# A change to a kernel

A Trainium2 kernel in raw Bass. Each change is traced through the code before it is run; then its result is given, and at the end why.

## The inputs

From the reference program:

~~~python
D_MODEL = 1024
BATCH = 1
SEQ = 512
DEPTH = 2
N_MIXERS = 2
N_RWKV = (DEPTH + 1) // 2
N_CONV = DEPTH // 2
RWKV_HEAD = 64
RWKV_HEADS = D_MODEL // RWKV_HEAD
D_DECAY_LORA = 64
D_AAA_LORA = 64
D_GATE_LORA = 128
N_LERP = 6
LNX_EPS = RWKV_HEAD * 1e-5
CONV_WIDTH = 31
CONV_LN_EPS = 1e-5
N_GROUPS = 4
EXPERTS_PER_GROUP = 8
N_EXPERTS = N_GROUPS * EXPERTS_PER_GROUP
TOP_K = 2
D_EXPERT = D_MODEL // 4
RMS_EPS = 1e-6
kernel_name = "hybrid_rwkv7_conformer_hmoe"
_drawn_inputs = setup_inputs
def setup_inputs(seed: int = 0) -> dict:
    key = jax.random.key(seed)
    ks = iter(jax.random.split(key, 64))
    D, f = D_MODEL, jnp.float32
    def nrm(shape, scale):
        return jax.random.normal(next(ks), shape, f) * scale
    def unif(shape, lo, hi):
        return jax.random.uniform(next(ks), shape, f, lo, hi)
    n_idx = jnp.arange(D, dtype=f) / (D - 1)
    w0_base = -7.0 + 5.0 * n_idx ** 0.9 + 0.5
    inp = {}
    inp["x"] = nrm((BATCH, SEQ, D), 1.0)
    inp["norm1_g"] = 1.0 + nrm((DEPTH, D), 0.02)
    inp["norm2_g"] = 1.0 + nrm((DEPTH, D), 0.02)
    inp["final_g"] = 1.0 + nrm((D,), 0.02)
    R = N_RWKV
    inp["rwkv_mu"] = unif((R, N_LERP, D), 0.0, 1.0)
    inp["rwkv_w_rkv"] = nrm((R, 3, D, D), D ** -0.5)
    inp["rwkv_w0"] = w0_base[None] + nrm((R, D), 0.1)
    inp["rwkv_w1"] = nrm((R, D, D_DECAY_LORA), D ** -0.5)
    inp["rwkv_w2"] = nrm((R, D_DECAY_LORA, D), 0.1 * D_DECAY_LORA ** -0.5)
    inp["rwkv_a0"] = nrm((R, D), 0.1)
    inp["rwkv_a1"] = nrm((R, D, D_AAA_LORA), D ** -0.5)
    inp["rwkv_a2"] = nrm((R, D_AAA_LORA, D), 0.1 * D_AAA_LORA ** -0.5)
    inp["rwkv_g1"] = nrm((R, D, D_GATE_LORA), D ** -0.5)
    inp["rwkv_g2"] = nrm((R, D_GATE_LORA, D), D_GATE_LORA ** -0.5)
    inp["rwkv_k_k"] = 0.85 + nrm((R, D), 0.02)
    inp["rwkv_k_a"] = 1.0 + nrm((R, D), 0.02)
    inp["rwkv_r_k"] = -0.04 + nrm((R, RWKV_HEADS, RWKV_HEAD), 0.02)
    inp["rwkv_ln_g"] = 1.0 + nrm((R, D), 0.02)
    inp["rwkv_ln_b"] = nrm((R, D), 0.02)
    inp["rwkv_w_o"] = nrm((R, D, D), D ** -0.5)
    Cn = N_CONV
    inp["conv_w_pw1"] = nrm((Cn, D, 2 * D), D ** -0.5)
    inp["conv_b_pw1"] = nrm((Cn, 2 * D), 0.02)
    inp["conv_w_dw"] = nrm((Cn, CONV_WIDTH, D), CONV_WIDTH ** -0.5)
    inp["conv_b_dw"] = nrm((Cn, D), 0.02)
    inp["conv_ln_g"] = 1.0 + nrm((Cn, D), 0.02)
    inp["conv_ln_b"] = nrm((Cn, D), 0.02)
    inp["conv_w_pw2"] = nrm((Cn, D, D), D ** -0.5)
    inp["conv_b_pw2"] = nrm((Cn, D), 0.02)
    inp["moe_w_group"] = nrm((DEPTH, D, N_GROUPS), D ** -0.5)
    inp["moe_b_group"] = nrm((DEPTH, N_GROUPS), 0.01)
    inp["moe_w_expert"] = nrm((DEPTH, D, N_EXPERTS), D ** -0.5)
    inp["moe_b_expert"] = nrm((DEPTH, N_EXPERTS), 0.01)
    inp["moe_w_gate"] = nrm((DEPTH, N_EXPERTS, D, D_EXPERT), D ** -0.5)
    inp["moe_w_up"] = nrm((DEPTH, N_EXPERTS, D, D_EXPERT), D ** -0.5)
    inp["moe_w_down"] = nrm((DEPTH, N_EXPERTS, D_EXPERT, D), D_EXPERT ** -0.5)
    return inp
def setup_inputs(seed=0):
    import zlib
    import numpy as np
    out = dict(_drawn_inputs(seed))
    spreads = {}
    factors = {'final_g': 3.004,
     'rwkv_w1': 3.97,
     'rwkv_w2': 3.971,
     'conv_b_pw1': 2.74,
     'conv_ln_b': 2.846,
     'conv_b_pw2': 3.231,
     'moe_b_expert': 2.922}
    for name, (base, spread) in spreads.items():
        noise = np.random.default_rng([zlib.crc32(name.encode()), seed]).standard_normal(out[name].shape)
        drawn = base * np.exp(spread * noise) if base else spread * noise
        out[name] = __import__('jax').numpy.asarray(drawn.astype(out[name].dtype))
    for name, factor in factors.items():
        out[name] = (out[name] * factor).astype(out[name].dtype)
    return out
~~~

## The kernel

This version passes the check below. Parts that the changes do not touch are left out, as marked.

~~~python
import numpy as np
import concourse.bass as bass
from concourse import mybir
from contextlib import ExitStack
D = 1024
T = 512
DEPTH = 2
P = 128
TT = T // P
C = D // P
N_EXP = 32
N_GRP = 4
# ... lines 13 to 26 left out
    def take(self, *shape, parts=P):
        n = 1
        for s in shape:
            n *= s
        v = self.tensor[0:parts, self.at:self.at + n]
        self.at += n
        assert self.at <= self.tensor.shape[1], (self.at, self.tensor.shape)
        if len(shape) == 2:
            v = v.rearrange("p (a b) -> p a b", b=shape[1])
        if len(shape) == 3:
            v = v.rearrange("p (a b c) -> p a b c", b=shape[1], c=shape[2])
        return v
class Steps:
    def __init__(self, sem, n=0):
        self.sem, self.n = sem, n
# ... lines 42 to 47 left out
        self.made, self.sem, self.at, self.per_trip = made, sem, at, per_trip
    def by(self, trip):
        return self.per_trip * trip + self.at
    def now(self):
        assert self.made[0] % self.per_trip == self.at - 1, self.at
        self.made[0] += 1
        return self.sem
def signals(sem, n):
    made = [0]
    return [Signal(made, sem, i + 1, n) for i in range(n)]
class Turn:
    def __init__(self, sem, before):
        self.sem, self.before = sem, before
    def by(self, n):
        return self.before + n
def bass_hybrid_rwkv7_conformer_hmoe(nc, a, out):
# ... lines 64 to 69 left out
    AX = mybir.AxisListType
    ctx = ExitStack()
    with ctx:
        def sb(name, shape, dt=fp32):
            return ctx.enter_context(nc.sbuf_tensor(name, shape, dt))
        def sem(name):
            return ctx.enter_context(nc.semaphore(name))
# ... lines 77 to 79 left out
        earlier = sb("earlier", [P, P], bf16)
# ... lines 81 to 93 left out
        psum = ctx.enter_context(nc.psum_tensor("psum", [P, 8 * 512], fp32))
        bank = [psum[:, i * 512:(i + 1) * 512] for i in range(8)]
# ... lines 96 to 133 left out
        class Moe:
            def __init__(self, layer):
# ... lines 136 to 221 left out
                self.y_ready = sem("y_ready" + s)
# ... lines 223 to 265 left out
        def sp_moe_params(m, sp):
            i = m.layer
            with nc.allow_non_contiguous_dma("small router tables"):
                sp.dma_start(m.g_row, a["norm2_g"][i:i + 1, :].broadcast_to([P, D])).then_inc(m.params_in, 16)
# ... lines 270 to 273 left out
                sp.dma_start(m.b_route[:, 0:N_GRP],
                             a["moe_b_group"][i:i + 1, :].broadcast_to([P, N_GRP])).then_inc(m.params_in, 16)
                sp.dma_start(m.b_route[:, N_GRP:],
                             a["moe_b_expert"][i:i + 1, :].broadcast_to([P, N_EXP])).then_inc(m.params_in, 16)
# ... lines 278 to 310 left out
        def act_norm_rows(m, act, tile_ready, groups, g):
            first, end = groups[g]
            if g == 0:
                nc.scalar.preload_act_table_set("natural_log_exp_and_others")
            for t in range(first, end):
# ... lines 316 to 318 left out
                nc.scalar.activation(dump, h[:, t, :], ACT.Square, accum_out=m.ss[:, t:t + 1]).then_inc(m.squares.sem, 1)
            rstd = m.rstd[:, first:end]
# ... lines 321 to 337 left out
        def dve_norm(m, dve, tile_ready, groups):
# ... lines 339 to 348 left out
            for g, (first, end) in enumerate(groups):
                for t in range(first, end):
# ... lines 351 to 354 left out
                nc.vector.tensor_scalar(m.rstd[:, first:end], m.ss[:, first:end], 1.0 / D, RMS_EPS, ALU.mult,
# ... lines 356 to 402 left out
        def act_moe_norm(m, mixer, act):
            def square(t):
# ... lines 405 to 407 left out
                nc.scalar.activation(m.x[0], h[:, t, :], ACT.Square, accum_out=m.ss[:, t:t + 1]).then_inc(m.squares.sem, 1)
# ... lines 409 to 449 left out
        def dve_route(m, dve):
# ... lines 451 to 471 left out
            step(nc.vector.tensor_tensor(m.in_group, group_iota[:].unsqueeze(1).broadcast_to([P, TT, N_EXP]),
                                         m.gidx_f.unsqueeze(2).broadcast_to([P, TT, N_EXP]), ALU.is_equal))
# ... lines 474 to 482 left out
            for k in range(2):
                last = nc.vector.tensor_tensor(m.pick[:, :, k, :], expert_iota[:].unsqueeze(1).broadcast_to([P, TT, N_EXP]),
                                               m.eidx_f[:, :, k:k + 1].broadcast_to([P, TT, N_EXP]), ALU.is_equal)
# ... lines 486 to 488 left out
            step(nc.vector.tensor_tensor(m.gexp, m.logits[:, :, 0:N_GRP], m.gmax[:, :, 0:1].broadcast_to([P, TT, N_GRP]),
                                         ALU.subtract))
            step(nc.vector.tensor_tensor(m.ediff, m.emax[:, :, 1], m.emax[:, :, 0], ALU.subtract))
            assert st.n == GATES_SHIFTED
            rhs = m.route_rhs.rearrange("p (t k) n e -> p t k n e", k=2)
            nc.vector.tensor_tensor(rhs[:, :, :, 0, :], m.pick, token_low[:, 0:2].unsqueeze(1).unsqueeze(3)
                                    .broadcast_to([P, TT, 2, N_EXP]), ALU.mult)
            nc.vector.tensor_scalar(rhs[:, :, :, 1, :], m.pick, token_low[:, 2:3], None, ALU.mult)
            for n in range(2):
                last = nc.vector.tensor_tensor(rhs[:, :, :, 2 + n, :], m.pick, token_high[:, n, :].unsqueeze(2).unsqueeze(3)
                                               .broadcast_to([P, TT, 2, N_EXP]), ALU.mult)
# ... lines 500 to 506 left out
            summed = st.done(nc.vector.tensor_reduce(m.rank, m.ranked, AX.X, ALU.add))
            most = st.done(nc.vector.tensor_reduce(m.cmax, bank[3][:, TT * N_EXP:(TT + 1) * N_EXP], AX.X, ALU.max))
# ... lines 509 to 512 left out
            step(nc.vector.tensor_reduce(m.n_over, m.over, AX.X, ALU.add))
# ... lines 514 to 516 left out
            step(nc.vector.tensor_reduce(m.gsum, m.gexp, AX.X, ALU.add))
# ... lines 518 to 527 left out
        def pe_ranks(m, pe):
# ... lines 529 to 531 left out
            nc.tensor.matmul(bank[3][:, 0:TT * N_EXP], earlier[:], m.picks.rearrange("p t e -> p (t e)"), start=True,
                             stop=False, skip_group_check=True)
            nc.tensor.matmul(total, ones16[:], m.picks[:, TT - 1, :], start=False, stop=False, skip_group_check=True)
            for t in range(TT - 1):
                last = nc.tensor.matmul(bank[3][:, (t + 1) * N_EXP:(TT + 1) * N_EXP].rearrange("p (u e) -> p u e", e=N_EXP),
                                        ones16[:], m.picks[:, t:t + 1, :].broadcast_to([P, TT - t, N_EXP]), start=False,
                                        stop=(t == TT - 2), skip_group_check=True)
# ... lines 539 to 574 left out
        def pool_moe(m, pool):
# ... lines 576 to 578 left out
            pool.sem_inc(m.y_ready, FREE2)
# ... lines 580 to 595 left out
            with pool.Fori(0, rounds) as r:
# ... lines 597 to 606 left out
                def scatter(e):
                    pool.wait_ge(m.y_ready, N_EXP * r + (FREE2 + e + 1))
# ... lines 609 to 629 left out
        def pe_moe(m, pe):
# ... lines 631 to 633 left out
            with pe.Fori(0, rounds) as r:
# ... lines 635 to 661 left out
                def down(e):
                    j = e % RING
                    pe.wait_ge(m.zT_ready, N_EXP * r + (FREE1 + e + 1))
                    pe.wait_ge(m.y_ready, N_EXP * r + (e + 1))
# ... lines 666 to 687 left out
        def act_moe(m, act):
            rounds = load_rounds(m, act)
            with act.Fori(0, rounds) as r:
# ... lines 691 to 698 left out
                def take_y(e):
                    act.wait_ge(m.down_done, N_EXP * r + (FREE2 + e + 1))
                    act.wait_ge(m.y_free, N_EXP * r + (e + 1))
                    nc.scalar.copy(m.y[e % Y_RING], bank[6 + e % 2][:]).then_inc(m.y_ready, 1)
# ... lines 703 to 709 left out
        def dve_moe(m, dve):
            rounds = load_rounds(m, dve)
            with dve.Fori(0, rounds) as r:
                def take_rows(p):
                    dve.wait_ge(m.xT_in_psum, N_PAIRS * r + (p + 1))
                    flat = m.xT[p % 2].rearrange("p c s -> p (c s)")
                    nc.vector.tensor_copy(flat[:, 0:512], bank[0][:])
                    nc.vector.tensor_copy(flat[:, 512:1024], bank[1][:]).then_inc(m.xT_ready, 1)
# ... lines 718 to 746 left out
        CH = 64
        HD = 64
        NCH = T // CH
        CP = NCH // 2
        PAIRS = D // P
        DECAY = float(np.exp(-0.5))
        N_VEC = 8
        W0, A0, KK, KA, RK, LNG, LNB, KA1 = range(N_VEC)
        class Rwkv:
            def __init__(self):
                m = Arena(big)
                self.layer = 0
                self.hnT = m.take(C, T)
                self.xr, self.xk, self.xv = (m.take(C, T) for _ in range(3))
                yg_at = last_region
                self.yg = big[:, yg_at:].rearrange("p (q t) -> p q t", t=T)
                assert yg_at >= moe[0].dead_at_end
                self.w = m.take(3, C, P)
                self.w_lora = m.take(2, P)
                self.w_g2 = m.take(P)
                self.hid = m.take(2, T)
                self.vec = m.take(N_VEC, PAIRS)
# ... lines 769 to 774 stand in the diff
                self.mu = m.take(6, C)
                self.ss, self.rstd = m.take(TT), m.take(TT)
                self.keep = m.take(T)
                self.upper = m.take(CH)
                self.upper_incl = m.take(CH)
                self.u_in = m.take(CH)
                self.l_in, self.l_out = m.take(CH), m.take(CH)
                self.eye = m.take(CH)
                self.block16 = m.take(CH)
                self.tmp_mask = m.take(CH)
                self.heads = m.take(P)
                self.head_mean = m.take(P)
                tiles = m.at
                t = Arena(big, tiles)
                self.g_row = big[:, tiles + D:tiles + 2 * D]
                self.xx = big[:, tiles + 6 * D:tiles + 6 * D + C * T].rearrange("p (c t) -> p c t", t=T)
                self.xw = self.yg
                self.xa = big[:, tiles + 2 * D:tiles + 2 * D + C * T].rearrange("p (c t) -> p c t", t=T)
# ... lines 793 to 800 left out
                (self.ud, self.ld, self.lo_, self.mrb, self.lak, self.mrk, self.lv,
                 self.gi) = (lo.take(2, CP, CH) for _ in range(8))
                dead = Arena(big, hn_at)
                (self.att, self.btt, self.ktt, self.vt) = (dead.take(CP, P) for _ in range(4))
                self.dr, self.x1 = (dead.take(2, CP, 2 * CH) for _ in range(2))
                self.wz = self.dr
                (self.v1, self.u2, self.l2, self.u4, self.v2, self.l4) = (f.take(2, CP, CH) for _ in range(6))
# ... lines 808 to 811 left out
                self.st = f.take(NCH, HD)
                self.c1 = f.take(T)
                assert f.at <= yg_at
                self.yc = self.dr.rearrange("p h c t -> p (h c t)")[:, 0:T]
                self.y = self.dr.rearrange("p h c t -> p (h c t)")[:, T:2 * T]
                self.ysq = self.gi.rearrange("p b c t -> p (b c t)")
                self.yr = self.x1.rearrange("p h c t -> p (h c t)")[:, T:2 * T]
                self.wo = big[:, C * T:C * T + PAIRS * D].rearrange("p (q d) -> p q d", d=D)
                self.n_params = 2
                (self.squares, self.rstd_step, self.hn_ready, self.hnT_in_psum, self.hnT_ready) = norm_turns(0)
                (self.params_in, self.masks_ready, self.vec_in, self.vec_ready, self.lora_in,
                 self.w_in, self.lora2_in, self.g2_in, self.var_read, self.projected, self.s_ps, self.s_ready, self.pair_done,
                 self.wo_in, self.mix_ps, self.mixed) = (sem("rwkv_" + n) for n in (
                    "params_in masks_ready vec_in "
                    "vec_ready lora_in w_in lora2_in g2_in var_read projected s_ps s_ready pair_done wo_in mix_ps "
                    "mixed").split())
                self.xx_ready, self.lerped = sem("rwkv_xx_ready"), sem("rwkv_lerped")
                (self.hw_in_psum, self.ha_in_psum, self.hg_in_psum) = signals(sem("rwkv_hidden_in_psum"), 3)
                (self.hw_ready, self.ha_ready, self.hg_ready) = signals(sem("rwkv_hidden"), 3)
                (self.w_ps, self.a_ps, self.k_ps, self.r_ps, self.n2_ps, self.v_ps) = signals(sem("rwkv_prepared_tensor"), 6)
                (self.sig_ready, self.a_ready, self.kraw_ready, self.kk2_ready, self.rraw_ready, self.wc_ready,
                 self.winv_ready, self.wprev_ready, self.ln_ready, self.rs_ready, self.v_ready) = signals(sem("rwkv_prepared_scalar"), 11)
                (self.pv_ready, self.cum_ready, self.cprev_ready, self.km_ready, self.k2_ready, self.n2_ready,
                 self.kt_ready, self.kkn_ready, self.at_ready, self.kka_ready, self.bt_ready, self.rt_ready,
                 self.rk_ready) = signals(sem("rwkv_prepared_vector"), 13)
                (self.att_ps, self.btt_ps, self.ktt_ps, self.vt_ps, self.bonus_ps, self.ub_ps, self.lk_ps,
# ... lines 838 to 853 stand in the diff
            pe.sem_inc(pe_tick)
        def pool_rwkv_masks(m, pool):
            st = Steps(const_step, pool_consts.n)
            def step(ins):
                pool.wait_ge(const_step, st.done(ins))
            sel = nc.gpsimd.affine_select
            step(nc.gpsimd.memset(m.keep, 1.0))
            step(nc.gpsimd.memset(m.keep.rearrange("p (c t) -> p c t", t=CH)[:, :, 0:1], 0.0))
            step(nc.gpsimd.memset(m.heads, 0.0))
            step(nc.gpsimd.memset(m.head_mean, 0.0))
            for half in range(2):
                p = slice(half * CH, half * CH + CH)
                step(nc.gpsimd.memset(m.heads[p, half * HD:half * HD + HD], 1.0))
                step(nc.gpsimd.memset(m.head_mean[p, half * HD:half * HD + HD], 1.0 / HD))
                one = ones[p, 0:CH]
                step(sel(out=m.upper[p, :], in_=one, compare_op=ALU.is_gt, fill=0.0, base=0, pattern=[[1, CH]],
                         channel_multiplier=-1))
# ... lines 871 to 884 left out
            nc.gpsimd.tensor_tensor(m.l_out, m.l_out, m.l_in, ALU.subtract).then_inc(m.masks_ready, 1)
        def sp_rwkv(m, sp):
# ... lines 887 to 889 left out
            sp.dma_start(m.g_row, a["norm1_g"][0:1, :].broadcast_to([P, D])).then_inc(m.params_in, 16)
# ... lines 891 to 934 left out
        def dve_rwkv_differences(m, dve):
            dve.wait_ge(m.hnT_ready.sem, m.hnT_ready.by(2))
            nc.vector.tensor_scalar(m.xx[:, :, 0:1], m.hnT[:, :, 0:1], -1.0, None, ALU.mult)
            for t in range(TT):
                first, end = max(t * P, 1), (t + 1) * P
                dve.wait_ge(m.hnT_ready.sem, m.hnT_ready.by(2 * t + 2))
                nc.vector.tensor_tensor(m.xx[:, :, first:end], m.hnT[:, :, first - 1:end - 1], m.hnT[:, :, first:end],
                                        ALU.subtract).then_inc(m.xx_ready, 1)
# ... lines 943 to 952 left out
                ha = nc.tensor.matmul(bank[3][64:P], m.lora1[:, c, 64:P], m.xa[:, c, :], start=(c == 0), stop=(c == C - 1))
            hw.then_inc(m.hw_in_psum.now(), 1)
            ha.then_inc(m.ha_in_psum.now(), 1)
            for c in range(C):
                pe.wait_ge(m.lerped, lerped(5, c))
                last = nc.tensor.matmul(bank[4], m.lora1[:, c, P:2 * P], m.xg_[:, c, :], start=(c == 0), stop=(c == C - 1))
            last.then_inc(m.hg_in_psum.now(), 1)
        def act_rwkv_hidden(m, act):
            act.wait_ge(m.hw_in_psum.sem, m.hw_in_psum.by(0))
            nc.scalar.activation(m.hid[0:64, 0, :], bank[2][0:64, :], ACT.Tanh).then_inc(m.hw_ready.now(), 1)
            act.wait_ge(m.ha_in_psum.sem, m.ha_in_psum.by(0))
            nc.scalar.copy(m.hid[64:P, 0, :], bank[3][64:P, :]).then_inc(m.ha_ready.now(), 1)
            act_prepare_sigmoids(m, act, 0)
            act.wait_ge(m.hg_in_psum.sem, m.hg_in_psum.by(0))
            nc.scalar.activation(m.hid[:, 1, :], bank[4], ACT.Sigmoid).then_inc(m.hg_ready.now(), 1)
        def units():
            for hd in range(2):
# ... lines 970 to 975 stand in the diff
            return psum[:, i * 512:(i + 2) * 512].rearrange("p (b n) -> p b n", b=2)[:, :, lo_:lo_ + n]
        def flat(x):
            return x.rearrange("p a b c -> p (a b c)") if len(x.shape) == 4 else x.rearrange("p a b -> p (a b)")
        def pe_prepare_low_rank(m, pe, q):
            pe_wait(pe, m.lora2_in, 32 * q + 32)
            nc.tensor.matmul(bank[0], m.w_lora[0:64, q % 2], m.hid[0:64, 0, :], start=True, stop=True).then_inc(m.w_ps.now(), 1)
            nc.tensor.matmul(bank[1], m.w_lora[64:P, q % 2], m.hid[64:P, 0, :], start=True, stop=True).then_inc(m.a_ps.now(), 1)
        def project(m, n, x, b, c0, c1):
            for c in range(c0, c1):
                last = nc.tensor.matmul(bank[b], m.w[:, n, c, :], x[:, c, :], start=(c == 0), stop=(c == C - 1))
            return last
        def pe_prepare_k(m, pe, q, c0, c1):
            if c0 == 0:
                pe_wait(pe, m.w_in, 48 * q + 48)
                pe_wait(pe, m.sig_ready.sem, m.sig_ready.by(q))
            last = project(m, 1, m.xk, 0, c0, c1)
            if c1 == C:
                last.then_inc(m.k_ps.now(), 1)
        def pe_prepare_r(m, pe, q, c0, c1):
            if c0 == 0:
                pe_wait(pe, m.a_ready.sem, m.a_ready.by(q))
# ... lines 997 to 999 left out
        def pe_prepare_norm(m, pe, q):
            pe_wait(pe, m.kk2_ready.sem, m.kk2_ready.by(q))
            nc.tensor.matmul(bank[0], m.heads, m.kk2, start=True, stop=True).then_inc(m.n2_ps.now(), 1)
        def pe_prepare_v(m, pe, q, c0, c1):
            if c0 == 0:
                pe_wait(pe, m.rraw_ready.sem, m.rraw_ready.by(q))
            last = project(m, 2, m.xv, 1, c0, c1)
            if c1 == C:
                last.then_inc(m.v_ps.now(), 1)
                pe_wait(pe, m.v_ps.sem, m.v_ps.by(q))
# ... lines 1010 to 1016 left out
        def act_prepare_k(m, act, q):
            act.wait_ge(m.k_ps.sem, m.k_ps.by(q))
            nc.scalar.copy(m.kraw, bank[0]).then_inc(m.kraw_ready.now(), 1)
            nc.scalar.activation(m.kk2, bank[0], ACT.Square, scale=m.pv[:, KK:KK + 1]).then_inc(m.kk2_ready.now(), 1)
# ... lines 1021 to 1038 left out
        TTn, STT, TS = nc.vector.tensor_tensor, nc.vector.scalar_tensor_tensor, nc.vector.tensor_scalar
# ... lines 1040 to 1045 left out
        def dve_prepare_decays(m, dve, q):
# ... lines 1047 to 1049 left out
            TTn(m.cprev, m.cum, m.sig, ALU.subtract).then_inc(m.cprev_ready.now(), 1)
        def dve_prepare_k(m, dve, q):
# ... lines 1052 to 1054 left out
            TTn(m.k2, m.kraw, m.km, ALU.mult).then_inc(m.k2_ready.now(), 1)
        def dve_prepare_norm(m, dve, q):
            dve_wait(dve, q, m.n2_ps)
            TS(m.rs, bank[0], 1e-24, None, ALU.max).then_inc(m.n2_ready.now(), 1)
        def dve_prepare_rest(m, dve, q):
            dve_wait(dve, q, m.k2_ready, m.winv_ready)
            TTn(m.kt, m.k2, m.winv, ALU.mult).then_inc(m.kt_ready.now(), 1)
            dve_wait(dve, q, m.rs_ready)
            STT(out=m.kkn, in0=m.kraw, scalar=m.pv[:, KK:KK + 1], in1=m.rs, op0=ALU.mult,
                op1=ALU.mult).then_inc(m.kkn_ready.now(), 1)
            dve_wait(dve, q, m.kkn_ready, m.wprev_ready)
            STT(out=m.at, in0=m.kkn, scalar=-1.0, in1=m.wprev, op0=ALU.mult, op1=ALU.mult).then_inc(m.at_ready.now(), 1)
            TTn(m.kka, m.kkn, m.a, ALU.mult).then_inc(m.kka_ready.now(), 1)
            dve_wait(dve, q, m.kka_ready)
            TTn(m.bt, m.kka, m.winv, ALU.mult).then_inc(m.bt_ready.now(), 1)
            dve_wait(dve, q, m.rraw_ready, m.wc_ready)
            TTn(m.rt, m.rraw, m.wc, ALU.mult).then_inc(m.rt_ready.now(), 1)
# ... lines 1072 to 1080 stand in the diff
        def pe_rwkv_pair(m, pe, q, more, before):
            nq, p = q + 1, q - 1
            def wait(*results):
                for s in results:
                    pe_wait(pe, s.sem, s.by(q))
            def mix_first(nh, c0, c1):
                for c in range(c0, c1):
                    mix_add(m.yg, m.wo[:, c], 0, c, nh)
            def flip(src, b, done):
                for i in range(CP):
                    last = nc.tensor.transpose(bank[b][:, i * P:(i + 1) * P], src[:, i * P:(i + 1) * P], ident[:])
                last.then_inc(done.now(), 1)
            wait(m.rk_ready)
            flip(m.at, 3, m.att_ps)
            flip(m.bt, 4, m.btt_ps)
            flip(m.kt, 5, m.ktt_ps)
# ... lines 1097 to 1103 stand in the diff
            if before:
                pe_moment_var(m, pe, p, 6)
            def product(lhs, rhs, b, lo_):
                for hd, cp, par in units():
                    c = slice((2 * cp + par) * CH, (2 * cp + par + 1) * CH)
                    last = nc.tensor.matmul(bank[b + hd][half(par), lo_ + cp * CH:lo_ + (cp + 1) * CH],
                                            lhs[half(hd), c], rhs[half(hd), c], start=True, stop=True)
                return last
            wait(m.vt_ready, m.att_ready)
            product(m.bt, m.at, 2, 0)
            product(m.bt, m.rt, 2, 256).then_inc(m.ub_ps.now(), 1)
            wait(m.btt_ready, m.ktt_ready)
            product(m.kt, m.at, 4, 0)
            product(m.kt, m.rt, 4, 256).then_inc(m.lk_ps.now(), 1)
            wait(m.bv_ready)
            if before:
                pe_wait(pe, m.var_read, q)
# ... lines 1121 to 1123 left out
            def blocks(lhs, rhs, b, n=CH, lo_=0):
                for hd, cp, par in units():
                    o = bank[b] if n == CH else bank[b + hd]
                    at = (hd * CP + cp) * CH if n == CH else cp * 2 * CH + lo_
                    w = rhs(hd, cp, par)
                    last = nc.tensor.matmul(o[half(par), at:at + w.shape[1]], lhs(hd, cp, par), w, start=True, stop=True)
                return last
            def mat(x):
                return lambda hd, cp, par: x[half(par), hd, cp, :]
            def tok(x):
                return lambda hd, cp, par: x[half(par), cp, hd * HD:(hd + 1) * HD]
            wait(m.masked_l)
            blocks(mat(m.ld), mat(m.ud), 2).then_inc(m.u2_ps.now(), 1)
            blocks(mat(m.ud), mat(m.ld), 3).then_inc(m.l2_ps.now(), 1)
            if more:
                pe_prepare_k(m, pe, nq, 4, C)
            wait(m.l2_ready, m.u2_ready, m.v1_ready)
            blocks(mat(m.l2), mat(m.u2), 4).then_inc(m.u4_ps.now(), 1)
            blocks(mat(m.l2), mat(m.v1), 5).then_inc(m.v2_ps.now(), 1)
            blocks(mat(m.u2), mat(m.l2), 6).then_inc(m.l4_ps.now(), 1)
            blocks(mat(m.lak), tok(m.vt), 7).then_inc(m.lv_ps.now(), 1)
# ... lines 1145 to 1151 left out
            blocks(mat(m.l4), mat(m.v2), 2).then_inc(m.v4_ps.now(), 1)
            wait(m.u4_ready)
            blocks(mat(m.u4), mat(m.l4), 3).then_inc(m.l8_ps.now(), 1)
# ... lines 1155 to 1159 left out
            blocks(mat(m.l8), mat(m.v4), 4).then_inc(m.dt_ps.now(), 1)
# ... lines 1161 to 1165 left out
            blocks(mat(m.lo_), mat(m.dt), 5).then_inc(m.mm_ps.now(), 1)
            blocks(mat(m.dt), mat(m.lo_), 6).then_inc(m.mt_ps.now(), 1)
            wait(m.lv_ready)
            blocks(mat(m.dt), tok(m.att), 2, n=2 * CH)
            blocks(mat(m.dt), mat(m.lv), 2, n=2 * CH, lo_=CH).then_inc(m.dr_ps.now(), 1)
            wait(m.mm_ready, m.mt_ready)
            blocks(mat(m.mt), mat(m.mm), 7).then_inc(m.m2_ps.now(), 1)
            if more:
                pe_prepare_r(m, pe, nq, 6, C)
            else:
                mix_first(1, 4, 5)
            wait(m.dr_ready)
            blocks(mat(m.mm), mat(m.dr), 4, n=2 * CH).then_inc(m.x1_ps.now(), 1)
            if more:
                pe_prepare_norm(m, pe, nq)
                pe_prepare_v(m, pe, nq, 0, 2)
            else:
                mix_first(1, 5, 6)
            wait(m.m2_ready, m.x1_ready)
            blocks(mat(m.m2), mat(m.x1), 6, n=2 * CH).then_inc(m.wz_ps.now(), 1)
            if more:
                pe_prepare_v(m, pe, nq, 2, 4)
# ... lines 1188 to 1212 stand in the diff
            pe_wait(pe, m.g2_in, 16 * q + 16)
            nc.tensor.matmul(bank[0], m.w_g2, m.hid[:, 1, :], start=True, stop=True).then_inc(m.g_ps.now(), 1)
            wait(m.gi_ready, m.rh_ready)
            wait(m.z_ps)
            for c in range(NCH):
                cp, par = c // 2, c % 2
                pe_wait(pe, m.s_ready, NCH * q + c + 1)
                if c + 1 < NCH:
                    for hd in range(2):
                        last = nc.tensor.matmul(bank[4 + par][half(hd), cp * CH:(cp + 1) * CH],
                                                m.gi[half(hd), par, cp, :], m.st[half(hd), c, :], start=False, stop=True,
                                                skip_group_check=True)
                    last.then_inc(m.s_ps, 1)
                for hd in range(2):
                    last = nc.tensor.matmul(bank[6 + par][half(hd), cp * CH:(cp + 1) * CH], m.st[half(hd), c, :],
                                            m.rh[half(hd), par, cp, :], start=False, stop=True, skip_group_check=True)
                if c == NCH - 1:
                    last.then_inc(m.y_ps.now(), 1)
                if more and c < 4:
                    pe_prepare_v(m, pe, nq, 4 + c, 5 + c)
                if not more and c == 0:
                    wait(m.g_ready)
# ... lines 1235 to 1245 stand in the diff
            act.wait_ge(m.yln_ready.sem, m.yln_ready.by(p))
            nc.scalar.activation(m.yr, m.yr, ACT.Exp, scale=-0.5).then_inc(m.yrstd.now(), 1)
        def act_rwkv_pair(m, act, q, more, before):
            nq, p = q + 1, q - 1
# ... lines 1250 to 1261 stand in the diff
            take(m.l2_ps, flat(m.l2), bank[3], m.l2_ready)
            if more:
                act_prepare_k(m, act, nq)
            take(m.u4_ps, flat(m.u4), bank[4], m.u4_ready)
            take(m.l4_ps, flat(m.l4), bank[6], m.l4_ready)
            take(m.lv_ps, flat(m.lv), bank[7], m.lv_ready)
            take(m.l8_ps, flat(m.l8), bank[3], m.l8_ready)
            take(m.mm_ps, flat(m.mm), bank[5], m.mm_ready)
            take(m.dr_ps, flat(m.dr), psum[:, 2 * 512:4 * 512], m.dr_ready)
            take(m.m2_ps, flat(m.m2), bank[7], m.m2_ready)
            if more:
                act_prepare_r(m, act, nq)
                act_prepare_decays(m, act, nq)
                act_prepare_norm(m, act, nq)
            take(m.g_ps, m.g, bank[0], m.g_ready)
            for c in range(NCH - 1):
                cp, par = c // 2, c % 2
                act.wait_ge(m.s_ps, (NCH - 1) * q + c + 1)
                nc.scalar.activation(m.st[:, c + 1, :], bank[4 + par][:, cp * CH:(cp + 1) * CH], ACT.Copy,
                                     scale=m.wend[:, c:c + 1]).then_inc(m.s_ready, 1)
            if more:
                act_prepare_v(m, act, nq)
            act.wait_ge(m.y_ps.sem, m.y_ps.by(q))
            nc.scalar.copy(m.y.rearrange("p (c b t) -> p b c t", b=2, t=CH),
                           two_banks(6, 0, 256).rearrange("p b (c t) -> p b c t", t=CH)).then_inc(m.y_ready.now(), 1)
# ... lines 1287 to 1302 stand in the diff
            dve_wait(dve, p, m.yn2_ready)
            TTn(m.yg[:, bass.ds(p, 1), :].rearrange("p o t -> p (o t)"), m.yc, m.c1, ALU.add).then_inc(m.pair_done, 1)
        def dve_rwkv_pair(m, dve, q, more, before):
            nq, p = q + 1, q - 1
            def w(*results):
                dve_wait(dve, q, *results)
            w(m.wc_ready)
            if before:
# ... lines 1311 to 1318 stand in the diff
                dve_prepare_vectors(m, dve, nq)
            if before:
                dve_moment_var(m, dve, p, 6)
            def mask(x):
                return x.unsqueeze(1).unsqueeze(1).broadcast_to([P, 2, CP, CH])
            def four(x):
                return x.rearrange("p b (c t) -> p b c t", t=CH)
            w(m.ub_ps)
            TTn(m.ud, four(two_banks(2, 0, 256)), mask(m.u_in), ALU.mult).then_inc(m.ud_ready.now(), 1)
            TTn(m.mrb, four(two_banks(2, 256, 256)), mask(m.upper_incl), ALU.mult).then_inc(m.masked_ub.now(), 1)
            w(m.lk_ps)
            TTn(m.lak, four(two_banks(4, 0, 256)), mask(m.upper), ALU.mult)
            TTn(m.mrk, four(two_banks(4, 256, 256)), mask(m.upper_incl), ALU.mult).then_inc(m.masked_lk.now(), 1)
            w(m.l_ps)
            lb = four(two_banks(6, 0, 256))
            TTn(m.ld, lb, mask(m.l_in), ALU.mult)
            TTn(m.lo_, lb, mask(m.l_out), ALU.mult).then_inc(m.masked_l.now(), 1)
            w(m.ud_ready)
            TTn(m.v1, m.ud, mask(m.eye), ALU.add).then_inc(m.v1_ready.now(), 1)
            w(m.u2_ps)
            nc.vector.tensor_copy(flat(m.u2), bank[2]).then_inc(m.u2_ready.now(), 1)
            if more:
                dve_prepare_decays(m, dve, nq)
            if before:
                dve_moment_out(m, dve, p)
            w(m.v1_ready, m.v2_ps)
            TTn(flat(m.v2), bank[5], flat(m.v1), ALU.add).then_inc(m.v2_ready.now(), 1)
            w(m.v2_ready, m.v4_ps)
            TTn(flat(m.v4), bank[2], flat(m.v2), ALU.add).then_inc(m.v4_ready.now(), 1)
# ... lines 1348 to 1350 left out
            TTn(flat(m.dt), bank[4], flat(m.v4), ALU.add).then_inc(m.dt_ready.now(), 1)
            w(m.mt_ps)
            nc.vector.tensor_copy(flat(m.mt), bank[6]).then_inc(m.mt_ready.now(), 1)
            w(m.x1_ps, m.dr_ready)
            TTn(flat(m.x1), psum[:, 4 * 512:6 * 512], flat(m.dr), ALU.add).then_inc(m.x1_ready.now(), 1)
            if more:
                dve_prepare_norm(m, dve, nq)
            w(m.wz_ps, m.x1_ready)
            TTn(flat(m.wz), psum[:, 6 * 512:8 * 512], flat(m.x1), ALU.add).then_inc(m.wz_ready.now(), 1)
            w(m.rg_ps, m.wz_ready)
            TTn(m.gi, four(two_banks(2, 256, 256)), mask(m.eye), ALU.add).then_inc(m.gi_ready.now(), 1)
            TTn(m.rh, four(two_banks(2, 0, 256)), m.rt.rearrange("p (c b t) -> p b c t", b=2, t=CH),
                ALU.add).then_inc(m.rh_ready.now(), 1)
            nc.vector.memset(m.st[:, 0, :], 0.0).then_inc(m.s_ready, 1)
            if more:
                w(m.rh_ready)
                dve_prepare_rest(m, dve, nq)
            nc.vector.tensor_copy(m.pt, m.vec[:, LNG:LNB + 1, bass.ds(q, 1)].rearrange("p n o -> p (n o)")
                                  ).then_inc(m.pt_ready.now(), 1)
            w(m.pt_ready, m.g_ready, m.bv_ready)
# ... lines 1371 to 1377 stand in the diff
        def mix_add(src, wts, t, c, nh):
            return nc.tensor.matmul(bank[4 * (t % 2) + nh], src[:, c, t * P:(t + 1) * P],
                                    wts[:, nh * 512:(nh + 1) * 512], start=(c == 0), stop=(c == C - 1))
        def pe_mix_out(m, pe, src, wts, src_ready, after, begun=0):
            def add(t, c):
                for nh in range(2):
                    last = mix_add(src, wts[c], t, c, nh)
                if c == C - 1:
                    last.then_inc(m.mix_ps, 1)
            for c in range(C):
                pe.wait_ge(src_ready, c + 1)
                if c >= begun:
                    add(0, c)
                add(1, c)
            for t in range(2, TT):
                pe.wait_ge(m.mixed, t - 1)
                for c in range(C):
# ... lines 1395 to 1479 left out
        class Conv:
            def __init__(self):
# ... lines 1482 to 1485 left out
                first = Arena(conv_w1)
                self.w1 = [first.take(C, 2, P) for _ in range(2)]
# ... lines 1488 to 1506 left out
                (self.params_in, self.vec_in, self.w1_in0, self.w1_in1, self.w2_in, self.pads_ready, self.up_ps, self.sig_ready,
                 self.gated, self.tap, self.co_ready, self.mean_ps, self.centred, self.sq_ready, self.var_ps,
                 self.rs_step, self.normed_, self.act_ready, self.mix_ps, self.mixed, self.bias_in, self.biased,
                 self.mean_of_ready, self.diag_ready, self.taps_ps) = (sem("conv_" + n) for n in (
                    "params_in vec_in w1_in0 w1_in1 "
                    "w2_in pads_ready up_ps sig_ready gated tap co_ready mean_ps centred sq_ready "
                    "var_ps rs_step normed_ act_ready mix_ps mixed bias_in biased mean_of_ready "
# ... lines 1514 to 1529 left out
        def sp_conv(m, sp, memory_free):
            memory_free()
            sp.dma_start(m.g_row, a["norm1_g"][1:2, :].broadcast_to([P, D])).then_inc(m.params_in, 16)
# ... lines 1533 to 1539 left out
            sp.dma_start(m.g_row, a["conv_b_pw2"][0:1, :].broadcast_to([P, D])).then_inc(m.bias_in, 16)
# ... lines 1541 to 1547 left out
        def pe_conv(m, pe):
            pe_norm(m, pe)
            pe.wait_ge(m.hnT_ready.sem, m.hnT_ready.by(2 * TT))
            def up(g, b):
                q = 2 * g + b
                pe_wait(pe, m.w1_in0 if b == 0 else m.w1_in1, 32 * g + 32)
                pe_wait(pe, m.gated, q + 1)
# ... lines 1555 to 1559 left out
            def last_taps(q, b):
                pe_wait(pe, m.gated, FREE2 + q + 1)
                pe_wait(pe, m.diag_ready, q + 1)
                pe_wait(pe, m.co_ready, q + 1)
# ... lines 1564 to 1581 left out
            last.then_inc(m.mean_ps, 1)
            for q in range(C):
                pe.wait_ge(m.sq_ready, q + 1)
                nc.tensor.matmul(bank[1], m.mean_of, m.sq[q % 2], start=(q == 0),
                                 stop=(q == C - 1)).then_inc(m.var_ps, 1)
# ... lines 1587 to 1589 left out
        def act_conv(m, act, tile_ready):
# ... lines 1591 to 1604 left out
            for q in range(C):
                act.wait_ge(m.centred, q + 1)
                if q >= 2:
                    act.wait_ge(m.var_ps, q - 1)
                nc.scalar.activation(m.sq[q % 2], m.co[:, q, :], ACT.Square).then_inc(m.sq_ready, 1)
# ... lines 1610 to 1617 left out
        def dve_conv(m, dve, tile_ready):
# ... lines 1619 to 1652 left out
            dve.wait_ge(m.mean_ps, 1)
            nc.vector.tensor_copy(m.mean, bank[0]).then_inc(m.mean_of_ready, 1)
            dve.wait_ge(m.mean_of_ready, 2)
            for q in range(C):
                nc.vector.tensor_tensor(m.co[:, q, :], m.co[:, q, :], m.mean, ALU.subtract).then_inc(m.centred, 1)
# ... lines 1658 to 1660 left out
            dve.wait_ge(m.var_ps, C)
# ... lines 1662 to 1678 left out
        def _(sp):
# ... lines 1680 to 1712 left out
            sp.dma_start(fin.g_row, a["final_g"].rearrange("(o d) -> o d", o=1).broadcast_to([P, D])
# ... lines 1714 to 1777 left out
~~~

## The check

Each version is built for the chip and then run in the instruction-level simulator with its race detector on. The run must end, and the outputs must be finite and agree with the reference within bounds. A version can fail by a data race, a semaphore race, a deadlock, NaN or inf, wrong values, a read of memory that it has not written, or a refusal by the build. The simulator fills memory that was never written with NaN and refuses most reads of bytes that still belong to an earlier tile.

## Change 1, to the kernel above

~~~diff
--- before.py
+++ after.py
@@ -769,6 +769,7 @@
                 self.pv = m.take(N_VEC)
                 self.pt = m.take(2)
                 self.wend = m.take(NCH)
+                self.vsum = m.take(2 * CP)
                 hn_at = m.at
                 self.hn = [m.take(D) for _ in range(2)]
                 self.lora1 = m.take(C, 2 * 64 + P)
@@ -838,16 +839,17 @@
                  self.l_ps, self.u2_ps, self.l2_ps, self.u4_ps, self.v2_ps, self.l4_ps, self.lv_ps, self.v4_ps,
                  self.l8_ps, self.dt_ps, self.mm_ps, self.mt_ps, self.dr_ps, self.m2_ps, self.x1_ps, self.wz_ps,
                  self.rg_ps, self.z_ps, self.g_ps, self.y_ps) = signals(sem("rwkv_tensor_results"), 27)
-                (self.mean_ps, self.var_ps) = signals(sem("rwkv_moments_in_psum"), 2)
-                (self.att_ready, self.btt_ready, self.ktt_ready, self.vt_ready, self.l2_ready, self.u4_ready,
+                (self.var_ps,) = signals(sem("rwkv_moments_in_psum"), 1)
+                (self.att_ready, self.btt_ready, self.ktt_ready, self.l2_ready, self.u4_ready,
                  self.l4_ready, self.lv_ready, self.l8_ready, self.mm_ready, self.dr_ready, self.m2_ready,
-                 self.g_ready, self.y_ready) = signals(sem("rwkv_scalar_results"), 14)
+                 self.g_ready, self.y_ready) = signals(sem("rwkv_scalar_results"), 13)
                 (self.ysq_ready, self.yln_ready, self.yrstd) = signals(sem("rwkv_moments_scalar"), 3)
                 (self.wend_ready, self.bv_ready, self.ud_ready, self.masked_ub, self.masked_lk, self.masked_l,
                  self.v1_ready, self.u2_ready, self.v2_ready, self.v4_ready, self.dt_ready, self.mt_ready,
                  self.x1_ready, self.wz_ready, self.gi_ready, self.rh_ready, self.pt_ready,
                  self.c1_ready) = signals(sem("rwkv_vector_results"), 18)
-                (self.yc_ready, self.yn1_ready, self.yn2_ready) = signals(sem("rwkv_normed_vector"), 3)
+                (self.yn1_ready, self.yn2_ready) = signals(sem("rwkv_normed_vector"), 2)
+                (self.vsum_ready, self.vt_ready) = signals(sem("rwkv_centred_values"), 2)
         rw = Rwkv()
         def pe_wait(pe, s, value):
             pe.wait_ge(s, value)
@@ -970,6 +972,10 @@
                 for cp in range(CP):
                     for par in range(2):
                         yield hd, cp, par
+        def quadrants():
+            for cp in range(CP):
+                for hd, par in ((0, 0), (1, 1), (0, 1), (1, 0)):
+                    yield hd, cp, par
         def half(i):
             return slice(64 * i, 64 * i + 64)
         def two_banks(i, lo_, n):
@@ -1072,9 +1078,6 @@
             dve_wait(dve, q, m.cprev_ready)
             STT(out=m.rk, in0=m.rraw, scalar=m.pv[:, RK:RK + 1], in1=m.k2, op0=ALU.mult,
                 op1=ALU.mult).then_inc(m.rk_ready.now(), 1)
-        def pe_moment_mean(m, pe, p, b):
-            pe_wait(pe, m.y_ready.sem, m.y_ready.by(p))
-            nc.tensor.matmul(bank[b], m.head_mean, m.y, start=True, stop=True).then_inc(m.mean_ps.now(), 1)
         def pe_moment_var(m, pe, p, b):
             pe_wait(pe, m.ysq_ready.sem, m.ysq_ready.by(p))
             nc.tensor.matmul(bank[b], m.head_mean, m.ysq, start=True, stop=True).then_inc(m.var_ps.now(), 1)
@@ -1097,7 +1100,7 @@
             wait(m.v_ready)
             flip(m.v, 2, m.vt_ps)
             if before:
-                pe_moment_mean(m, pe, p, 6)
+                pe_wait(pe, m.y_ready.sem, m.y_ready.by(p))
             nc.tensor.matmul(bank[7], m.heads, m.rk, start=True, stop=True).then_inc(m.bonus_ps.now(), 1)
             if more:
                 pe_prepare_low_rank(m, pe, nq)
@@ -1188,25 +1191,25 @@
             else:
                 mix_first(1, 6, PAIRS - 1)
             wait(m.wz_ready)
-            for hd, cp, par in units():
-                w = m.wz[half(par), hd, cp, 0:CH]
-                nc.tensor.matmul(bank[2 + par][half(hd), cp * CH:(cp + 1) * CH], w, m.mrb[half(par), hd, cp, :],
-                                 start=True, stop=True)
-                last = nc.tensor.matmul(bank[2 + par][half(hd), 256 + cp * CH:256 + (cp + 1) * CH], w,
-                                        m.btt[half(par), cp, hd * HD:(hd + 1) * HD], start=True, stop=True)
+            for hd, cp, par in quadrants():
+                nc.tensor.matmul(bank[2 + par][half(hd), cp * CH:(cp + 1) * CH], m.wz[half(par), hd, cp, 0:CH],
+                                 m.mrb[half(par), hd, cp, :], start=True, stop=True)
+            for hd, cp, par in quadrants():
+                last = nc.tensor.matmul(bank[2 + par][half(hd), 256 + cp * CH:256 + (cp + 1) * CH],
+                                        m.wz[half(par), hd, cp, 0:CH], m.btt[half(par), cp, hd * HD:(hd + 1) * HD],
+                                        start=True, stop=True)
             last.then_inc(m.rg_ps.now(), 1)
-            for hd, cp, par in units():
-                z = m.wz[half(par), hd, cp, CH:2 * CH]
-                v = m.vt[half(par), cp, hd * HD:(hd + 1) * HD]
-                o = bank[4 + par][half(hd), cp * CH:(cp + 1) * CH]
-                nc.tensor.matmul(o, m.btt[half(par), cp, hd * HD:(hd + 1) * HD], z, start=(cp == 0), stop=False,
-                                 skip_group_check=True)
-                nc.tensor.matmul(o, m.ktt[half(par), cp, hd * HD:(hd + 1) * HD], v, start=False, stop=False,
-                                 skip_group_check=True)
-                o = bank[6 + par][half(hd), cp * CH:(cp + 1) * CH]
-                nc.tensor.matmul(o, z, m.mrb[half(par), hd, cp, :], start=(cp == 0), stop=False, skip_group_check=True)
-                last = nc.tensor.matmul(o, v, m.mrk[half(par), hd, cp, :], start=False, stop=False,
-                                        skip_group_check=True)
+            def add_to(b, lhs, rhs, first):
+                for hd, cp, par in quadrants():
+                    last = nc.tensor.matmul(bank[b + par][half(hd), cp * CH:(cp + 1) * CH], lhs(hd, cp, par),
+                                            rhs(hd, cp, par), start=(first and cp == 0), stop=False, skip_group_check=True)
+                return last
+            def z_of(hd, cp, par):
+                return m.wz[half(par), hd, cp, CH:2 * CH]
+            add_to(4, tok(m.btt), z_of, True)
+            add_to(4, tok(m.ktt), tok(m.vt), False)
+            add_to(6, z_of, mat(m.mrb), True)
+            last = add_to(6, tok(m.vt), mat(m.mrk), False)
             last.then_inc(m.z_ps.now(), 1)
             if more:
                 pe_wait(pe, m.n2_ready.sem, m.n2_ready.by(nq))
@@ -1235,11 +1238,10 @@
                 if not more and c < PAIRS - 1:
                     mix_first(0, c, c + 1)
             if not more:
-                pe_moment_mean(m, pe, q, 2)
                 pe_moment_var(m, pe, q, 3)
         def act_moment_square(m, act, p):
-            act.wait_ge(m.yc_ready.sem, m.yc_ready.by(p))
-            nc.scalar.activation(m.ysq, m.yc, ACT.Square).then_inc(m.ysq_ready.now(), 1)
+            act.wait_ge(m.y_ready.sem, m.y_ready.by(p))
+            nc.scalar.activation(m.ysq, m.y, ACT.Square).then_inc(m.ysq_ready.now(), 1)
         def act_moment_rstd(m, act, p):
             act.wait_ge(m.var_read, p + 1)
             nc.scalar.activation(m.yr, m.yr, ACT.Ln).then_inc(m.yln_ready.now(), 1)
@@ -1250,12 +1252,12 @@
             def take(s, dst, src, done):
                 act.wait_ge(s.sem, s.by(q))
                 nc.scalar.copy(dst, src).then_inc(done.now(), 1)
+            if before:
+                act_moment_square(m, act, p)
             take(m.att_ps, flat(m.att), bank[3], m.att_ready)
             take(m.btt_ps, flat(m.btt), bank[4], m.btt_ready)
             take(m.ktt_ps, flat(m.ktt), bank[5], m.ktt_ready)
-            take(m.vt_ps, flat(m.vt), bank[2], m.vt_ready)
             if before:
-                act_moment_square(m, act, p)
                 act_moment_rstd(m, act, p)
             if more:
                 act_prepare_sigmoids(m, act, nq)
@@ -1287,16 +1289,12 @@
             if not more:
                 act_moment_square(m, act, q)
                 act_moment_rstd(m, act, q)
-        def dve_moment_centre(m, dve, p, b):
-            dve.wait_ge(m.y_ready.sem, m.y_ready.by(p))
-            dve.wait_ge(m.mean_ps.sem, m.mean_ps.by(p))
-            TTn(m.yc, m.y, bank[b], ALU.subtract).then_inc(m.yc_ready.now(), 1)
         def dve_moment_var(m, dve, p, b):
             dve.wait_ge(m.var_ps.sem, m.var_ps.by(p))
             TS(m.yr, bank[b], 1.0, LNX_EPS, ALU.mult, ALU.add).then_inc(m.var_read, 1)
         def dve_moment_out(m, dve, p):
             dve_wait(dve, p, m.yrstd)
-            TTn(m.yc, m.yc, m.yr, ALU.mult).then_inc(m.yn1_ready.now(), 1)
+            TTn(m.yc, m.y, m.yr, ALU.mult).then_inc(m.yn1_ready.now(), 1)
             dve_wait(dve, p, m.yn1_ready)
             STT(out=m.yc, in0=m.yc, scalar=m.pt[:, 0:1], in1=m.g, op0=ALU.mult,
                 op1=ALU.mult).then_inc(m.yn2_ready.now(), 1)
@@ -1311,8 +1309,12 @@
                 dve_wait(dve, p, m.y_ready)
             nc.vector.tensor_copy(m.wend, m.wc.rearrange("p (c t) -> p c t", t=CH)[:, :, CH - 1]
                                   ).then_inc(m.wend_ready.now(), 1)
-            if before:
-                dve_moment_centre(m, dve, p, 6)
+            w(m.vt_ps)
+            values = bank[2].rearrange("p (u i) -> p u i", i=HD)
+            nc.vector.tensor_reduce(m.vsum, values, AX.X, ALU.add).then_inc(m.vsum_ready.now(), 1)
+            w(m.vsum_ready)
+            STT(out=m.vt.rearrange("p c (h i) -> p (c h) i", i=HD), in0=m.vsum.unsqueeze(2).broadcast_to([P, 2 * CP, HD]),
+                scalar=-1.0 / HD, in1=values, op0=ALU.mult, op1=ALU.add).then_inc(m.vt_ready.now(), 1)
             w(m.bonus_ps, m.v_ready)
             TTn(m.bv, bank[7], m.v, ALU.mult).then_inc(m.bv_ready.now(), 1)
             if more:
@@ -1371,7 +1373,6 @@
             STT(out=m.c1, in0=m.bv, scalar=m.pt[:, 1:2], in1=m.g, op0=ALU.add, op1=ALU.mult).then_inc(m.c1_ready.now(), 1)
             w(m.c1_ready)
             if not more:
-                dve_moment_centre(m, dve, q, 2)
                 dve_moment_var(m, dve, q, 3)
                 dve_moment_out(m, dve, q)
                 dve.wait_ge(m.pair_done, q + 1)
~~~

### Trace

1. Hunks in order.
- Arena: `self.vsum = m.take(2 * CP)`, 8 words, before `hn_at`, so everything after it moves 32 bytes.
- Signals: `mean_ps`, `yc_ready` go; scalar results 14 to 13 without `vt_ready`; new semaphore "rwkv_centred_values" with `vsum_ready`, `vt_ready`.
- New generator `quadrants()`.
- `pe_moment_mean` goes; in the pair a bare wait on `y_ready.by(p)` takes its place before the bonus matmul in bank 7.
- The rg matmuls (banks 2, 3) and z matmuls (banks 4 to 7) are reordered through `quadrants` and `add_to`.
- The final mean in bank 2 goes.
- ACT: the square reads `m.y`, waits `y_ready`, and moves to the head of the pair; the `vt` copy goes.
- DVE: the centring of y goes; `moment_out` reads `m.y`; `vt` is now made from bank 2 by a reduce and an STT.

2. Algebra. Is centring the values the same as centring y? y is (z, mrb) + (vt, mrk) + (st, rh). z comes from `blocks(mat(m.dt), mat(m.lv))`, and lv from `blocks(mat(m.lak), tok(m.vt))`, linear in vt. The state gets btt·z + ktt·v, starts from `memset(m.st[:, 0, :], 0.0)`, and is scaled per key partition by `wend`. The value index i is never mixed, so a zero mean over i in vt gives a zero mean over i in y, up to rounding. `head_mean` averages the 64 partitions of a head in y, which are the value index (`st` is the stationary operand). The bonus uses `m.v`, uncentred, and enters after the normalisation, as before. The w part (`dt` times `att`) holds no value. The algebra holds.

3. Shapes. Bank 2 holds 512 columns = 4 blocks of 128 channels; "(u i)" with i=64 gives u=8, and u = 2c+h. vsum has 2*CP = 8 columns. The output "p c (h i) -> p (c h) i" has strides 128 and 64, which merge into one step of 64. in0 is [P,8,1] broadcast to 64. The STT computes vsum·(-1/64) + value. Only `values` is in PSUM, so the single-PSUM-input rule of the Trainium skill's PSUM page is met; vsum is in SBUF. All operands start at partition 0.

4. Same-engine read after write: the reduce writes vsum, and the STT reads it after `w(m.vsum_ready)`. The VectorE page demands such a semaphore wait, and it is there.

5. Signal counts. `now()` asserts the order. Scalar list: att, btt, ktt, l2, u4, l4, lv, l8, mm, dr, m2, g, y = 13, and ACT takes them in that order. Centred list: vsum then vt, at 1,2 in trip 0; 7,8 in trip 3; 15,16 in trip 7. var_ps has period 1: p=0 needs 1; the last pair needs 7, then 8. yn1, yn2 have period 2 and two calls. The 27 tensor results keep their order; the 18 vector results too, as wend still precedes bv. Each semaphore has one incrementing engine in the printed code.

6. Bank 2. DVE reads it twice; may PE overwrite it first? PE's next writes are `product(m.bt, m.at, 2, 0)`, into banks 2 and 3, after `wait(m.vt_ready, m.att_ready)`. vt_ready fires when the STT ends, att_ready when ACT has left bank 3. Meanwhile PE writes banks 7, 0, 1 and 6, and ACT reads 3, 4, 5. No engine shares bank 2 with DVE.

7. The vt bytes in SBUF. Trip q≥1: the last readers are PE's z matmuls of p; DVE has waited `dve_wait(dve, p, m.y_ready)`, which follows y_ps, and MATMULs complete in order. Trip 0: vt is words 1536 to 2047 past `hn_at`, the second half of hn[1]. PE's transposes of hn precede `vt_ps`, and DVE waits on that. PE reads vt for lv and z after the vt_ready wait.

8. Removed waits. The mean block held PE's y_ready wait, which keeps the bonus off bank 7 while ACT copies y from banks 6 and 7; the bare wait retains it. `pe_moment_var` in bank 6 waits for `ysq_ready`, which lies after ACT's y copy. In the last pair var goes to bank 3 after PE's gi_ready/rh_ready wait, and ysq_ready(q) covers y.

9. ysq shares gi. At the head of trip q ACT overwrites it; the last gi readers are PE's state matmuls of p, before y_ps, which ACT awaited for y. DVE's next gi write waits rg_ps(q), after PE's var matmul. `y_ready.by(p)` is also the wait that orders ACT's own y write with its square.

10. y now lives longer. It is dr[512:1024]; DVE reads it in `moment_out`, midway through trip q. Who rewrites it? ACT's dr copy after dr_ps(q). PE's dr needs dt, whose DVE result comes after v2 and v4, after `dve_wait(dve, p, m.yn1_ready)`. So the read is finished. yc is dr[0:512], disjoint from y. Its new first write overwrites wz of p, whose readers ended before y_ready(p). In the last pair DVE passes var_ps(7) and yrstd(7), which come after y_ready(7).

11. Cycle? Trip q: PE reaches vt_ps needing only rk_ready, v_ready. DVE needs wc_ready, y_ready(p), vt_ps. ACT's square needs its own finished y_ready. PE's bonus needs y_ready(p). PE's var needs ysq_ready, DVE's var_read needs var_ps and bonus_ps, ACT's rstd needs var_read. PE then waits vt_ready, which needs none of those. No loop appears. The body of `dve_prepare_vectors` is left out, but its place relative to var_read is unchanged.

12. Reordered groups. `quadrants` at cp=0 gives (0,0),(1,1),(0,1),(1,0): each (bank b+par, half hd) once, and only these start. `first_mm` clears bank × written quadrants; four distinct regions, each cleared before anything of its group. At cp=1..3 bits of new columns are clear, so the first call overwrites; the second call, start=False everywhere, adds. The rg group starts every time, but nothing accumulates and data of columns 0 to 255 survives a clear of bits. Operands match the old ones: btt·z, ktt·v, z·mrb, v·mrk. Row tile is half(par), bank b+par: different row tiles never write one bank here, so no row-tile collision. z_ps is waited on before the state matmuls change row tile.

13. Space: 8 more words per partition. The total and the slack under `assert f.at <= yg_at` cannot be formed, since the size of `big` and lines 793 to 800 and 808 to 811 are left out. Other uses of the removed names in left-out lines cannot be checked.

14. Weighing. No printed line shows a fault. The riskiest new access is DVE's double read of bank 2 and its write of vt in place of ACT; PE's `wait(m.vt_ready, m.att_ready)` and DVE's `w(m.vt_ps)` close it. The longer-lived y is closed by the yn1 wait ahead of dt. What remains is the unseen space assertion and small rounding in the mean. The forecast is a pass.

Verdict before the run: it passes the check (chance of passing: 86 in 100).

### Result

The version passed the check. It also gave the right result on a Trainium2 chip.

## Why change 1 passed

A near version failed with a data race:

~~~text
PsumBankConflict: PSUM bank conflict (core 0): PE WRITE(psum) and the earlier Activation READ(psum) both use PSUM bank 7, partitions 0-31, and nothing orders them: the earlier instruction is Activation instruction #59 and engine PE is only synchronized with Activation instructions through #58.
Prior Instruction I-2195 : ACT TensorCopy wait:S[rwkv_tensor_results]>=27 out=[dt.float32@big_set+23514:[[43980, 128], [64, 2], [128, 4], [1, 64]]] in=[dt.float32@psum_set+3072:[[4096, 128], [512, 2], [1, 256]]]  update:S[rwkv_scalar_results]++1
[cut]
~~~

From that version to this one:

~~~diff
--- before.py
+++ after.py
@@ -1100,4 +1100,6 @@
             wait(m.v_ready)
             flip(m.v, 2, m.vt_ps)
+            if before:
+                pe_wait(pe, m.y_ready.sem, m.y_ready.by(p))
             nc.tensor.matmul(bank[7], m.heads, m.rk, start=True, stop=True).then_inc(m.bonus_ps.now(), 1)
             if more:
~~~

The easiest break is bank 7 at the start of a pair with `before` set. ACT ends the previous pair by copying `two_banks(6, 0, 256)`, which is banks 6 and 7, into `m.y`. PE then writes `bank[7]` with the bonus matmul. The old `pe_moment_mean` stood just before that matmul and carried `pe_wait(pe, m.y_ready.sem, m.y_ready.by(p))`. The change removes the mean matmul but keeps that wait bare in the same place.

The other waits ahead of the bonus do not cover the copy. `v_ready` comes from `act_prepare_v`, which ACT issues before it, and `rk_ready` comes from DVE work that does not wait for it.

The near version lacks exactly this wait. Its message shows ACT reading from `psum_set+3072`, bank 6, over two banks after `rwkv_tensor_results` reaches 27, the first pair's `y_ps`. PE is ordered only through #58, while the read is #59. The PE instruction is not named; it is likely the bonus matmul of the second pair.

The rule comes from the message, and the Trainium skill's PSUM page agrees: two engines must be kept apart per bank and quadrant. In the passing kernel the wait inside `pe_moment_mean` gave this order.

The trace in hindsight. The forecast was right. Step 8 decided it: it listed the wait that went with the removed mean block, named the bank 7 bonus and ACT's copy from banks 6 and 7, and found the bare wait that retains the order. One side remark in step 5 is false as worded: not every semaphore in the printed code has one incrementing engine, since `m.s_ready` is incremented by DVE's memset of `m.st[:, 0, :]` and by ACT's state copies. The change does not touch those increments, so the verdict does not rest on it. Step 13 rested on left-out lines, the space behind `assert f.at <= yg_at` and unseen uses of removed names; the accepted build settles both. The left-out body of `dve_prepare_vectors` in step 11 hid no deadlock in the run. The rounding doubt in step 14 is settled within the check's bounds, and the chip run also gave the right result.

To carry over. When a removed matmul helper also held a semaphore wait, check which later writes of that engine relied on it, here the next write to a PSUM bank that another engine may still be copying out.
